# A change to a kernel

A Trainium2 kernel in Tile. Each change is traced through the code before it is run; then its result is given, and at the end why.

## The inputs

From the reference program:

~~~python
D_MODEL = 2048
BATCH = 1
SEQ = 256
DEPTH = 1
DEC_BATCH = 8
DEC_SEQ = 1
PAST_LEN = 2048
PAGE_SIZE = 128
POOL_WINDOWS = (2, 4, 8, 16)
N_POOL_GROUPS = len(POOL_WINDOWS)
POOL_GROUP_DIM = D_MODEL // 8
POOL_DIM = N_POOL_GROUPS * POOL_GROUP_DIM
POOL_BUF = max(POOL_WINDOWS) - 1
GDN_HEAD_DIM = 128
GDN_HEADS = D_MODEL // GDN_HEAD_DIM
GDN_DIM = GDN_HEADS * GDN_HEAD_DIM
QKV_DIM = 3 * GDN_DIM
CONV_WIDTH = 4
CONV_BUF = CONV_WIDTH - 1
CHUNK = 64
D_FF = -(-8 * D_MODEL // (3 * 256)) * 256
PLE_DIM = 256
EPS = 1e-6
POOL_OFF = 0
QKV_OFF = POOL_OFF + POOL_DIM
Z_OFF = QKV_OFF + QKV_DIM
A_OFF = Z_OFF + GDN_DIM
B_OFF = A_OFF + GDN_HEADS
GP_OFF = B_OFF + GDN_HEADS
GG_OFF = GP_OFF + D_MODEL
IN_COLS = GG_OFF + D_MODEL
kernel_name = "pool_gdn_gated_hybrid_step"
_drawn_inputs = setup_inputs
def setup_inputs(seed: int = 0) -> dict:
    key = jax.random.key(seed)
    ks = jax.random.split(key, 24)
    nrm = lambda k, s, sc: jax.random.normal(k, s, jnp.float32) * sc
    L = DEPTH
    u = jax.random.uniform(ks[10], (L, GDN_HEADS), jnp.float32)
    dt = jnp.exp(u * (math.log(0.1) - math.log(1e-3)) + math.log(1e-3))
    return {
        "x_prompt": nrm(ks[0], (BATCH, SEQ, D_MODEL), 1.0),
        "x_sample": nrm(ks[1], (DEC_BATCH, DEC_SEQ, D_MODEL), 1.0),
        "p_prompt": nrm(ks[2], (L, BATCH, SEQ, PLE_DIM), 1.0),
        "p_sample": nrm(ks[3], (L, DEC_BATCH, DEC_SEQ, PLE_DIM), 1.0),
        "state_pool": nrm(ks[4], (L, DEC_BATCH, POOL_BUF, POOL_DIM), 1.0),
        "state_conv": nrm(ks[5], (L, DEC_BATCH, CONV_BUF, QKV_DIM), 1.0),
        "state_ssm": nrm(ks[6], (L, DEC_BATCH, GDN_HEADS, GDN_HEAD_DIM, GDN_HEAD_DIM), 0.1),
        "norm_mix": 1.0 + nrm(ks[7], (L, D_MODEL), 0.02),
        "w_in": nrm(ks[8], (L, D_MODEL, IN_COLS), D_MODEL ** -0.5),
        "pool_w": nrm(ks[9], (L, N_POOL_GROUPS, POOL_GROUP_DIM, POOL_GROUP_DIM), POOL_GROUP_DIM ** -0.5),
        "pool_scale": 1.0 + nrm(ks[11], (L, POOL_DIM), 0.02),
        "conv_w": nrm(ks[12], (L, CONV_WIDTH, QKV_DIM), CONV_WIDTH ** -0.5),
        "a_log": jnp.log(jax.random.uniform(ks[13], (L, GDN_HEADS), jnp.float32, 1.0, 16.0)),
        "dt_bias": dt + jnp.log(-jnp.expm1(-dt)),
        "gdn_norm": 1.0 + nrm(ks[14], (L, GDN_HEAD_DIM), 0.02),
        "w_pool_up": nrm(ks[15], (L, POOL_DIM, D_MODEL), POOL_DIM ** -0.5),
        "w_gdn_up": nrm(ks[16], (L, GDN_DIM, D_MODEL), GDN_DIM ** -0.5),
        "w_o": nrm(ks[17], (L, D_MODEL, D_MODEL), D_MODEL ** -0.5),
        "norm_ffn": 1.0 + nrm(ks[18], (L, D_MODEL), 0.02),
        "w_gate_up": nrm(ks[19], (L, D_MODEL, 2 * D_FF), D_MODEL ** -0.5),
        "w_down": nrm(ks[20], (L, D_FF, D_MODEL), D_FF ** -0.5),
        "w_ple": nrm(ks[21], (L, PLE_DIM, D_MODEL), PLE_DIM ** -0.5),
        "w_ple_gate": nrm(ks[22], (L, D_MODEL, D_MODEL), D_MODEL ** -0.5),
        "norm_final": 1.0 + nrm(ks[23], (D_MODEL,), 0.02),
    }
def setup_inputs(seed=0):
    import zlib
    import numpy as np
    out = dict(_drawn_inputs(seed))
    spreads = {}
    factors = {'pool_scale': 6.626, 'gdn_norm': 8.0, 'norm_ffn': 4.567, 'norm_final': 2.884}
    for name, (base, spread) in spreads.items():
        noise = np.random.default_rng([zlib.crc32(name.encode()), seed]).standard_normal(out[name].shape)
        drawn = base * np.exp(spread * noise) if base else spread * noise
        out[name] = __import__('jax').numpy.asarray(drawn.astype(out[name].dtype))
    for name, factor in factors.items():
        out[name] = (out[name] * factor).astype(out[name].dtype)
    return out
~~~

## The kernel

This version passes the check below. Parts that the changes do not touch are left out, as marked.

~~~python
from contextlib import ExitStack
import concourse.bass as bass
import concourse.tile as tile
from concourse import mybir
from concourse.masks import make_identity
from concourse._compat import with_exitstack
F32 = mybir.dt.float32
F32R = mybir.dt.float32r
AF = mybir.ActivationFunctionType
ALU = mybir.AluOpType
AX = mybir.AxisListType
P = 128
TP = 256
NS = 8
NT = TP + NS
D = 2048
KT = D // P
H = 16
HD = 128
DFF = 5632
EPS = 1e-6
# ... lines 22 to 39 stand in the diff
        return None if ap is None else self.boxed(ap)
    def boxed(self, ap):
        dims = [tuple(d) for d in ap.ap]
        n = ap.tensor.name
        if "DRam" in type(ap.tensor).__name__ or len(dims) < 2:
            hi = ap.offset + sum(st * (k - 1) for st, k in dims)
            return n, 0, 1, ap.offset, hi + 1, None
        ps, np_ = dims[0]
        ps = ps or 1
        p0, lo = divmod(ap.offset, ps)
        hi = lo + sum(st * (k - 1) for st, k in dims[1:])
        return n, p0, p0 + np_, lo, hi + 1, dims
    def ready(self, b):
        t = 0.0
        for p0, p1, lo, hi, at in self.w.get(b[0], ()):
# ... lines 55 to 68 left out
    def cost(self, i, ins, out):
        kind, eng = type(i).__name__, str(i.engine).split(".")[-1]
        n = max([self.free(b) for b in ins + out if b] + [1])
        if kind == "InstMatmult":
            n = self.free(ins[0])
            mode = (i.tile_size, i.tile_position)
            r = "float32r" in str(i.ins[0].dtype)
            if i.is_transpose:
                t = max(n * 0.8333 + 2, 60)
            elif r:
                t = max(n * 0.4514 + 2.5, 107)
# ... lines 80 to 107 stand in the diff
            self.bb = self.nc.cur_bb.bb
        lst = self.nc.cur_bb.bb.instructions
        done = 0.0
        for k in range(self.seen, len(lst)):
            i = lst[k]
            eng = str(i.engine).split(".")[-1]
            if eng not in self.T or type(i).__name__.startswith("Bass"):
                continue
            ins = [b for b in map(self.box, i.ins) if b]
            out = [b for b in map(self.box, i.outs) if b]
            at = max([self.T[eng], floor] + [self.ready(b) for b in ins])
# ... lines 119 to 127 stand in the diff
                    self.wrote(b, end)
                if not store:
                    done = max(done, end)
                continue
            held, more = self.cost(i, ins, out)
            self.T[eng] = at + held
            end = at + held + more
# ... lines 135 to 139 left out
class Step:
    def __init__(self, ctx, tc, ins, outs):
# ... lines 142 to 144 left out
        ps = bass.MemoryType.PSUM
        self.cp = ctx.enter_context(tc.tile_pool(name="cp", bufs=1))
        self.big = ctx.enter_context(tc.tile_pool(name="big", bufs=6))
        self.wp = ctx.enter_context(tc.tile_pool(name="wp", bufs=4))
        self.ev = ctx.enter_context(tc.tile_pool(name="ev", bufs=4))
        self.accp = ctx.enter_context(tc.tile_pool(name="accp", bufs=4, space=ps))
# ... lines 151 to 168 stand in the diff
        return len(self.nc.cur_bb.bb.instructions)
    def pin(self):
        ins = self.nc.cur_bb.bb.instructions
        for k in range(self.npin, len(ins)):
            i = ins[k]
            e = str(i.engine)
            if type(i).__name__.startswith("Bass"):
# ... lines 176 to 187 left out
    def now(self):
        return self.model.T["PE"]
    def behind(self):
        T = self.model.T
# ... lines 192 to 200 stand in the diff
        if isinstance(c, tuple):
            return False, c[0]
        if c < -1:
# ... lines 204 to 209 stand in the diff
    def tick(self):
        self.note()
        for gen in list(self.paced):
            n = self.skip.get(id(gen), 1) - 1
            self.skip[id(gen)] = n
# ... lines 215 to 257 stand in the diff
    def e1(self, name, w=NT):
        return self.ev.tile([P, 16 + NT], F32, tag="e1", name=self.nm(name), bufs=8)[:, :w]
    def nm(self, s):
        self.n += 1
        return f"{s}_{self.n}"
    def B(self, name, dt=F32):
        return self.big.tile([P, KT * NT], dt, tag="B", name=self.nm(name))
    def B3(self, name, dt=F32):
# ... lines 266 to 272 stand in the diff
    def sub(self, out, a, b, eng=None):
        (eng or self.nc.vector).tensor_tensor(out=out, in0=a, in1=b, op=ALU.subtract)
    def mul(self, out, a, b, eng=None):
        (eng or self.nc.vector).tensor_tensor(out=out, in0=a, in1=b, op=ALU.mult)
    def stt(self, out, a, s, b, op0=ALU.mult, op1=ALU.add):
        self.nc.vector.scalar_tensor_tensor(out=out, in0=a, scalar=s, in1=b, op0=op0, op1=op1)
    def ts(self, out, a, s1, s2=None, op0=ALU.mult, op1=None, eng=None):
        kw = {} if op1 is None else {"op1": op1}
        (eng or self.nc.vector).tensor_scalar(out=out, in0=a, scalar1=s1, scalar2=s2, op0=op0, **kw)
    def act(self, out, a, f, **kw):
        self.nc.scalar.activation(out, a, f, **kw)
    def copy(self, out, a):
        self.nc.scalar.activation(out, a, AF.Copy)
    def scl(self, out, a, s):
        self.nc.scalar.activation(out, a, AF.Identity, scale=s)
    def dma(self, out, in_):
        self.nc.sync.dma_start(out, in_)
    def fast(self, out, in_):
        self.nc.scalar.dma_start(out, in_)
    def mm(self, out, lhsT, rhs, start=True, stop=True):
        self.nc.tensor.matmul(out, lhsT, rhs, start=start, stop=stop)
    def tr(self, out, in_):
        k = in_.shape[0]
        self.nc.tensor.transpose(out=out, in_=in_, identity=self.ident[:k, :k])
    def split(self, hi, lo, src):
        self.copy(hi, src)
        self.sub(lo, src, hi.bitcast(F32))
    def powr(self, out, in_, e):
        n = in_.shape[1]
        t = self.mhalf if e < 0 else self.phalf
        self.nc.gpsimd.tensor_tensor(out=out, in0=in_, in1=t[: in_.shape[0], :n], op=ALU.pow)
    def stream(self):
        i = self.i
        w_in = i["w_in"][0]
        def cols(src, r0, K, c0, n=512):
            for c in range(c0, c0 + n, 256):
                for k in range(0, K, KB):
                    yield src, r0 + k, min(KB, K - k), c, 256
        def wide(src, K, c0):
            for k in range(0, K, 2):
# ... lines 313 to 319 stand in the diff
                    yield from wi(1024 + part * D + hg * 512)
        yield from wi(9248)
        yield from wi(9248 + 512)
        yield from wi(9248 + 1024)
        yield from wi(0)
        yield from wi(512)
        yield from wi(11296)
# ... lines 327 to 346 left out
    def wload(self):
        a = next(self.strm, None)
        if a is None:
            return
        src, k0, nk, c0, n = a
        raw = self.wp.tile([P, 1024], F32, tag="wr", name=self.nm("wr"), bufs=3)[:, :nk * n]
        raw = raw.rearrange("p (k c) -> p k c", c=n)
        self.note()
        self.nc.sync.dma_start(raw, src[k0 * P:(k0 + nk) * P, c0:c0 + n].rearrange("(k p) c -> p k c", p=P))
        self.note(self.splits[-3] if len(self.splits) > 2 else 0.0)
        self.raws.append((raw, nk, n))
    def wsplit(self):
        self.note()
        raw, nk, n = self.raws.pop(0)
# ... lines 361 to 370 stand in the diff
                self.wload()
                if not self.raws:
                    break
            self.wsplit()
        while len(self.raws) < self.LD:
            n = len(self.raws)
            self.wload()
            if len(self.raws) == n:
                break
        return self.pre.pop(0)
# ... lines 381 to 393 stand in the diff
                        l = wl[:, kk, m * P:(m + 1) * P]
                        self.mm(accs[m], h, xh[:, k], start=(k == 0), stop=False)
                        self.mm(accs[m], h, xl[:, k], start=False, stop=False)
                        self.mm(accs[m], l, xh[:, k], start=False, stop=(k == K - 1))
                        if kk == 1 and nk > 2:
                            self.tick()
                    if k0 + nk == K:
                        evac(m0 + m, accs[m])
                    self.tick()
    def consts(self):
        nc, cp, i = self.nc, self.cp, self.i
# ... lines 405 to 412 left out
    def consts2(self):
        nc, cp, i = self.nc, self.cp, self.i
# ... lines 415 to 447 left out
        self.g_mix = lambda k: self.nm_col[:, k:k + 1]
    def params2(self):
        nc, i = self.nc, self.i
        rows = self.e4("prow")[:41, :P]
        for r, (nm, n) in zip((0, 16, 32, 40), (("norm_ffn", 16), ("norm_final", 16),
                                                ("pool_scale", 8), ("gdn_norm", 1))):
            src = i[nm] if len(i[nm].shape) == 1 else i[nm][0]
            self.dma(rows[r:r + n, :], src.rearrange("(k p) -> k p", p=P))
        yield -1
        pp = self.ps("prm")
        self.tr(pp[:, :41], rows)
        yield -1
        pc = self.cp.tile([P, 41], F32, name="pcol")
        nc.vector.tensor_copy(pc, pp[:, :41])
        self.g_ffn = lambda k: pc[:, k:k + 1]
        self.g_fin = lambda k: pc[:, 16 + k:17 + k]
        self.p_sc = lambda k: pc[:, 32 + k:33 + k]
        self.g_gdn = pc[:, 40:41]
    def conv_load(self):
        nc, i = self.nc, self.i
        self.crow = self.e4("crow")[:96, :2 * P].rearrange("r (j p) -> r j p", j=2)
        for j in range(2):
            self.dma(self.crow[:, j, :], i["conv_w"][0, 2 * j:2 * j + 2].rearrange("i (t p) -> (i t) p", p=P))
    def conv_state(self):
        nc, cp, i, o = self.nc, self.cp, self.i, self.o
        st = i["state_conv"][0]
        yield -9
        cpz = self.ps("cw")
        for j in range(2):
            self.tr(cpz[:, j * 96:(j + 1) * 96], self.crow[:, j, :])
        load = lambda r: self.dma(rows[r], st[:, r, :].rearrange("b (t p) -> t b p", p=P))
        rows = [self.e4("crows")[:48, :1024].rearrange("t (b p) -> t b p", b=NS)]
        load(0)
        yield -1
        self.cw = cp.tile([P, 4, 48], F32, name="cw")
        nc.vector.tensor_copy(self.cw.rearrange("p i t -> p (i t)"), cpz[:, :192])
        self.spre = cp.tile([P, 48, NS], F32, name="spre")
        yield -4
        for r in range(3):
            if r < 2:
                rows.append(self.e4("crows")[:48, :1024].rearrange("t (b p) -> t b p", b=NS))
                load(r + 1)
            p = self.ps("cst")[:, :384].rearrange("p (b t) -> p b t", b=NS)
            for b in range(NS):
                self.tr(p[:, b], rows[r][:, b])
            yield -1
            w = self.cw[:, r].unsqueeze(2).broadcast_to([P, 48, NS])
            pv = p.rearrange("p b t -> p t b")
            if r == 0:
                self.mul(self.spre, pv, w)
            else:
                tmp = self.e4("cstt")[:, :384].rearrange("p (t b) -> p t b", b=NS)
                self.mul(tmp, pv, w)
                self.add(self.spre, self.spre, tmp)
            if r < 2:
                yield -3
        self.dma(o["conv_s"][0, :, 0:2, :], i["state_conv"][0, :, 1:3, :])
    def load_x(self):
        i = self.i
        x = self.B("x")[:, :2 * D].rearrange("p (b d) -> p b d", b=2)
        xs = [self.e4("xs")[:NS, :1024] for _ in range(2)]
        for what in SEQ:
            if what == "w":
                self.wload()
            elif what == "n":
                self.params_load()
            elif what in (0, 1):
                self.dma(xs[what], i["x_sample"][:, 0, what * 1024:what * 1024 + 1024])
            else:
# ... lines 517 to 579 stand in the diff
            n = P if b < 2 else NS
            self.mm(p[:, b * P:b * P + n], r[:n, b:b + 1].broadcast_to([n, P]), self.ident[:n, :n])
        return p
    def decays(self):
        nc, cp, i = self.nc, self.cp, self.i
        pool = self.gw
        wv = lambda t: t[:, :KT * 32].rearrange("p (k c) -> p k c", k=KT)
        wab = wv(self.e4("wab"))
        self.dma(wab, i["w_in"][0, :, 9216:9248].rearrange("(k p) c -> p k c", p=P))
        alog = pool.tile([P, H], F32, name="alog", bufs=1)
        dtb = pool.tile([P, H], F32, name="dtb", bufs=1)
        self.dma(alog, i["a_log"][0:1, :].broadcast_to([P, H]))
        self.dma(dtb, i["dt_bias"][0:1, :].broadcast_to([P, H]))
        yield -1
# ... lines 594 to 608 stand in the diff
        pb = self.ps("abt")[:, :96].rearrange("p (b c) -> p b c", b=3)
        for b in range(3):
            n = P if b < 2 else NS
            self.tr(pb[:n, b], abf[:, b * P:b * P + n])
        yield -1
        for b in range(3):
            n = P if b < 2 else NS
# ... lines 616 to 670 left out
        gcT = pool.tile([96, P], F32, name="gcT", bufs=1)
        self.copy(gcT, gt)
        self.mul(dg[:, 1], idb, self.beta[:NS, 2, :].unsqueeze(2).broadcast_to([NS, H, NS]))
        self.ngc, self.gcT = ngc, gcT
# ... lines 675 to 680 left out
        self.copy(self.sc.rearrange("p a h b -> p (a h b)"), sp)
    def qkv(self, part, hg, dst, wide=None):
        nc, o = self.nc, self.o
        c0 = part * D + hg * 512
        tl = self.ev.tile([P, 44], F32, tag="tl", name=self.nm("tl"), bufs=2)
        tlv = tl.rearrange("p (t m) -> p m t", m=4)
        def evac(m, ps):
# ... lines 688 to 695 stand in the diff
                self.copy(tlv[:, m], u[:, 253:NT])
                if m == 3:
                    self.ready.add(("tl", part, hg))
            def b():
                tap(2)
                self.add(y[:, TP:NT], y[:, TP:NT], self.spre[:, j, :])
                tap(1)
                tap(0)
            def d():
# ... lines 705 to 712 stand in the diff
            yield self.at(tl)
            tp = self.ps("tlp")[:44, :P]
            self.tr(tp, tl)
            yield -1
            ts = self.ev.tile([44, P], F32, tag="tls", name=self.nm("tls"), bufs=2)
            self.copy(ts, tp)
# ... lines 719 to 725 left out
        for hh in range(2):
# ... lines 727 to 729 left out
    def gdn_room(self):
        sets = []
        for a in range(2):
            t = self.B("gset")
            cut = lambda n: t[:, n * 1024:(n + 1) * 1024]
            sets.append(dict(qk=cut(0).rearrange("p (h b c) -> p h b c", h=GH, b=2),
                             A=cut(1).rearrange("p (h b c) -> p h b c", h=GH, b=2),
                             Tt=cut(2).rearrange("p (a c) -> p a c", c=P),
                             Kt=cut(3).rearrange("p (h b c) -> p h b c", h=GH, b=2),
                             tm=t[:, 4096:4224]))
        t = self.B("gone")
        one = dict(at=t[:, 0:1024], tw=t[:, 1024:1536], V=t[:, 1536:2560], Tm=t[:, 2560:3584], X=t[:, 3584:4096])
        self.sets, self.one = sets, one
    def await_(self, flag):
        while flag not in self.ready:
            yield 0.1
    def gdn_a(self, hg, q, k):
        nc, gw = self.nc, self.gw
# ... lines 748 to 766 stand in the diff
            pm = self.ps("dmp").rearrange("p (j t) -> p j t", j=4)
            self.mm(pm, self.oner, rms[b], start=True, stop=False)
            self.mm(pm, self.idr, self.negr.unsqueeze(1).broadcast_to([P, 4, P]), start=False, stop=True)
            pms.append(pm)
        yield -1
        for b in range(2):
            for j in range(4):
                self.act(dm[:, j, b], pms[b][:, j], AF.Exp, bias=self.ngc[:, b * H + h0 + j:b * H + h0 + j + 1])
        yield 0.5
# ... lines 776 to 781 stand in the diff
                for hh in range(2):
                    h = 2 * g + hh
                    for b in range(2):
                        self.act(tm, pt[:, hh, b], AF.Square, accum_out=so[:, a, b, h:h + 1])
                if a == 0:
                    self.copy(Kt[:, 2 * g:2 * g + 2], pt)
# ... lines 788 to 808 left out
        for h in range(GH):
            pp = nxt
            for b in range(2):
                w = ws[:, b, h:h + 1]
                self.stt(qk[:, h, b], pp[:, b, 1], w, dm[:, h, b], ALU.mult, ALU.mult)
                self.stt(dm[:, h, b], pp[:, b, 0], w, dm[:, h, b], ALU.mult, ALU.mult)
            if h + 1 < GH:
# ... lines 816 to 821 stand in the diff
        two = self.one["tw"]
        tw = two[:, :256].rearrange("p (i l) -> p i l", i=32)
        twt = two[:, 256:].rearrange("p (l i) -> p l i", i=32)
# ... lines 825 to 849 left out
        self.gst[hg] = (A, srk, sse)
        yield -1
        self.ready.add(("inv", hg))
    def gdn_b(self, hg, q, k, v):
# ... lines 854 to 856 left out
        yield from self.await_((2, hg))
# ... lines 858 to 863 left out
        X = one["X"].rearrange("p (a c) -> p a c", c=64)
# ... lines 865 to 869 left out
        for a, src in enumerate((k, q, v)):
            self.copy(self.qkv_s[:, a, h0:h0 + GH], src[:, :, TP:NT])
        while hg not in self.gst:
# ... lines 873 to 876 left out
        for g in range(2):
            for hh in range(2):
                for b in range(2):
                    h = 2 * g + hh
                    self.scl(V[:, h, b], pt[:, hh, b], srk[:, b, h:h + 1])
# ... lines 882 to 887 stand in the diff
        yield -1
        sl = lambda i, n: slice(i * n, (i + 1) * n)
        px = self.ps("px").rearrange("p (a c) -> p a c", c=64)
        for e in (0, 2):
            E, O = sl(e, 32), sl(e + 1, 32)
            for a in range(G8):
                self.mm(px[O, a, 0:32], A[E, a, O], Tm[E, a, E])
# ... lines 895 to 899 left out
        py = self.ps("py").rearrange("p (a c) -> p a c", c=64)
# ... lines 901 to 913 left out
        lo, hi = slice(0, 64), slice(64, 128)
# ... lines 915 to 920 left out
        py = self.ps("py").rearrange("p (a c) -> p a c", c=64)
# ... lines 922 to 1002 left out
    def gdn_sample(self, pool):
# ... lines 1004 to 1069 left out
        for hg in range(4):
            self.tr(ksp[:96, hg], kst[:, hg].rearrange("p a n -> p (a n)"))
        yield -1
        ks = pool.tile([96, 4, P], F32R, name="ks")
        self.copy(ks, ksp[:96])
        kqp = [None]
        def kqmm(hg, h):
            while (hg, h) not in S:
# ... lines 1078 to 1084 stand in the diff
                    nc.tensor.matmul(kqp[0][32 * j:32 * j + wd, :P], kq[:, j, 16 * sl:16 * sl + wd],
                                     S[hg, h][:, 4 * (sl % 2) + j, :], start=(sl == 7), stop=(sl == 0),
                                     tile_position=(0, 32 * j))
        for h in order:
            yield -1
            yield from kqmm(0, h)
        yield -1
        for hg in range(4):
            cs = slice(hg * n32, (hg + 1) * n32)
# ... lines 1094 to 1120 left out
            rm = self.e4("rm", F32R)[:96, :NS * HD].rearrange("p (b e) -> p b e", b=NS)
# ... lines 1122 to 1155 left out
        self.powr(s3[:, 0:1], s3[:, 0:1], -0.5)
# ... lines 1157 to 1159 left out
        yield -1
        self.stt(ob, ob, self.g_gdn, pn, ALU.mult, ALU.mult)
        gv = self.go[:, :, TP:NT]
# ... lines 1163 to 1171 stand in the diff
            self.split(self.gh[:, j], self.gl[:, j], self.go[:, j])
            yield 0.35
    def pool_state(self):
        nc, i, o = self.nc, self.i, self.o
        rows = self.e4("sprow")[:120, :1024]
        self.dma(rows, i["state_pool"][0].rearrange("b r c -> (b r) c"))
        self.dma(o["pool_s"][0, :, 0:14, :], i["state_pool"][0, :, 1:15, :])
        yield -1
        pre = self.cp.tile([P, 8, NS], F32, name="ppre")
        for a in range(2):
            p = self.ps("spt")[:, :480].rearrange("p (t b r) -> p t b r", t=4, b=NS)
            for t in range(4):
                j = 4 * a + t
                self.tr(p[:, t].rearrange("p b r -> p (b r)"), rows[:, j * P:(j + 1) * P])
            yield -1
            for t in range(4):
                j = 4 * a + t
                nc.vector.tensor_reduce(pre[:, j], p[:, t, :, 16 - WIN[j // 2]:], axis=AX.X, op=ALU.add)
            yield 0.5
        self.ppre = pre
    def mixer(self):
        nc, i, o = self.nc, self.i, self.o
        pre = self.ppre
# ... lines 1195 to 1198 left out
        dh = db[:, :8 * NT].rearrange("p (k t) -> p k t", t=NT)
        dl = db[:, 8 * NT:].rearrange("p (k t) -> p k t", t=NT)
        for a in range(2):
            tl = self.ev.tile([P, 92], F32, tag="ptl", name=self.nm("ptl"), bufs=1)
            def evac(m, ps, tl=tl, a=a):
                j = 4 * a + m
# ... lines 1205 to 1211 stand in the diff
                    if m == 3:
                        self.ready.add(("ptl", a))
                    src, sh = up, 1
                    while sh < w:
                        dst = self.e1("sw", 16 + TP)
                        lo = 2 * sh - 1
                        self.add(dst[:, lo:], src[:, lo:16 + TP], src[:, lo - sh:16 + TP - sh])
                        src, sh = dst, 2 * sh
# ... lines 1220 to 1234 left out
            def tail(tl=tl, a=a):
# ... lines 1236 to 1241 left out
                ts = self.ev.tile([92, P], F32, tag="pts", name=self.nm("pts"), bufs=1)
                self.copy(ts, tp)
                yield -1
                cs = slice(512 * a, 512 * a + 512)
# ... lines 1246 to 1249 left out
        def mix():
            for g in range(4):
# ... lines 1252 to 1254 left out
                for m in range(2):
                    acc = self.accp.tile([P, 512], F32, tag="acc", name=self.nm("pacc"))[:, :NT]
                    for k in range(2):
# ... lines 1258 to 1262 left out
                        self.mm(acc, ls, dh[:, j], start=False, stop=(k == 1))
                    jo = 2 * g + m
                    self.scl(self.ph[:, jo], acc, self.p_sc(jo))
                    self.stt(self.pl[:, jo], acc, self.p_sc(jo), self.ph[:, jo].bitcast(F32), ALU.mult, ALU.subtract)
                    self.tick()
        return mix
    def gate(self, sg=None):
# ... lines 1270 to 1277 stand in the diff
        sg = self.pend[mg] if mg < 3 else self.gate()
        def evac(m, ps):
            self.mul(self.m1[:, 4 * mg + m], ps, sg[:, m])
        self.gemm(8, self.ph, self.pl, evac)
    def merge_gdn(self, mg):
        if mg == 3:
            self.main += [self.p_rows(), self.resid()]
        def evac(m, ps):
            j = 4 * mg + m
            mj = self.m1[:, j]
            sg = self.gg[:, j]
# ... lines 1289 to 1301 left out
        self.xh = self.B3("xnh", F32R)
        self.xl = self.B3("xnl", F32R)
# ... lines 1304 to 1390 left out
    def ple(self):
# ... lines 1392 to 1416 left out
        last = []
        for mg in range(4):
            sg = self.e4("sgp").rearrange("p (m t) -> p m t", m=4)
# ... lines 1420 to 1440 left out
        rc = [self.accp.tile([P, 512], F32, tag="acc", name=self.nm("acc")) for _ in range(3)]
# ... lines 1442 to 1449 left out
        for c in range(4):
            cs = slice(c * 512, (c + 1) * 512)
            for b in range(2):
                if b:
                    self.scl(y[:, b, cs], y[:, b, cs], r[:, b:b + 1])
                else:
                    self.ts(y[:, b, cs], y[:, b, cs], r[:, b:b + 1])
                self.dma(o["y_p"][0, b * P:(b + 1) * P, cs], y[:, b, cs])
        for c in range(2):
            self.ts(ys[c], ys[c], r[:NS, 2:3])
            self.dma(o["y_s"][:, 0, c * 1024:(c + 1) * 1024], ys[c])
# ... lines 1461 to 1475 stand in the diff
            for hg in range(4):
# ... lines 1477 to 1492 stand in the diff
            self.main.append(self.gdn_sample(sm))
            mix = self.mixer()
            self.gg = self.B3("gg")
# ... lines 1496 to 1514 left out
        self.room = 4.0
# ... lines 1516 to 1528 left out
def kernel(**inputs):
# ... lines 1530 to 1535 left out
    arrays, ins, outs = {}, {}, {}
    for name in _INS:
        a = _np.ascontiguousarray(inputs[name])
        arrays[f"in_{name}_dram"] = a
        ins[name] = nc.dram_tensor(f"in_{name}_dram", a.shape, _mybir.dt.from_np(a.dtype), kind="ExternalInput").ap()
    for i, (name, shape) in enumerate(_OUTS):
        outs[name] = nc.dram_tensor(f"out_{i}_dram", shape, F32, kind="ExternalOutput").ap()
# ... lines 1543 to 1546 left out
~~~

## The check

Each version is built for the chip and then run in the instruction-level simulator with its race detector on. The run must end, and the outputs must be finite and agree with the reference within bounds. A version can fail by a data race, a semaphore race, a deadlock, NaN or inf, wrong values, a read of memory that it has not written, or a refusal by the build. The simulator fills memory that was never written with NaN and refuses most reads of bytes that still belong to an earlier tile. Tile gives a tile its slot at its first write; tiles of one tag take their slots in the order in which the code first writes them, while other ready work may be reordered; a deadlock over slots is found when the kernel is built.

## Change 1, to the kernel above

~~~diff
--- before.py
+++ after.py
@@ -22,18 +22,17 @@
 WIN = (2, 4, 8, 16)
 KB = 4
 JS = 2
-NL = 5
-SEQ = ("n", "w", (0, 256), 0, (256, 512), (512, 768), "w", (768, 1024), (1024, 1280), "w",
-       (1280, 1536), 1, (1536, 2048))
+SEQ = ("n", (0, 256), 0, (256, 512), (512, 768), (768, 1024), "w", (1024, 1280), 1, (1280, 1536),
+       (1536, 2048), "w", "w")
 GH = 4
 class Model:
     SETS = {"Exp": "e", "Silu": "s", "Sigmoid": "g"}
     def __init__(self, nc):
         self.nc, self.seen, self.bb = nc, 0, None
         self.T = {e: 0.0 for e in ("PE", "DVE", "Activation", "Pool", "SP")}
-        self.ring = {}
+        self.ring = 0.0
         self.w = {}
-        self.mode, self.table = None, None
+        self.mode, self.table, self.pos = None, None, None
         self.last = {}
     def box(self, x):
         ap = getattr(x, "bass_ap", None)
@@ -80,28 +79,33 @@
             else:
                 t = 2 * max(n * 0.8333 + 4, 60)
             size = i.tile_size
-            if size not in (None, (128, 128)):
-                t /= min(4, 128 // min(size))
+            if size not in (None, (128, 128)) and i.tile_position != self.pos:
+                t = max(t / 4, 30)
+            self.pos = i.tile_position
             if size != self.mode:
                 t += 90
                 self.mode = size
             return t / 1e3, 0.30
+        ptr = kind == "InstTensorScalarPtr" or len([x for x in i.ins if hasattr(x, "bass_ap")]) > 2
         if eng == "DVE":
-            fast = kind in ("InstTensorCopy",) and not any(bass.MemoryType.PSUM in str(x) for x in (i.ins[0],))
-            return n / (1.92 if fast else 0.96) / 1e3 + 0.09, 0.15
+            return n / 960 + 0.16 + 0.06 * ptr, 0.15
         if eng == "Activation":
-            t = n / 1200 + 0.20
+            t = n / 1200 + 0.19
             if len([x for x in i.ins if hasattr(x, "bass_ap")]) > 1:
-                t += 0.09
+                t += 0.07
             if len(i.outs) > 1:
                 t += 0.2
             f = self.SETS.get(str(getattr(i, "func", "")).split(".")[-1])
             if f and f != self.table:
                 self.table = f
                 t += 1.3
-            return t, 0.10
+            return t, 0.15
         if eng == "Pool":
-            return 0.26 + 0.0022 * n, 0.10
+            if "Memset" in kind:
+                return 0.1 + 0.0009 * n, 0.1
+            if "pow" in str(getattr(i, "op", "")):
+                return 1.65, 0.1
+            return 0.45 + 0.0014 * n, 0.10
         return 0.05, 0.05
     def run(self, floor=0.0):
         if self.nc.cur_bb.bb is not self.bb and self.bb is None:
@@ -119,9 +123,11 @@
             if type(i).__name__ == "InstDMACopy":
                 self.T[eng] = at + 0.06
                 n = max(self.free(b) * (b[2] - b[1]) for b in ins + out) * 4
-                end = max(self.ring.get(eng, 0.0), at) + n / 320e3
-                self.ring[eng] = end
-                end += 2.6
+                end = max(self.ring, at) + n / 320e3
+                self.ring = end
+                end += 2.3
+                if eng == "Activation" and n > 200000:
+                    end += 7.0
                 store = out and out[0][5] is None and out[0][0].startswith("out_")
                 self.stored = end if store else getattr(self, "stored", 0.0)
                 for b in out:
@@ -151,18 +157,19 @@
         self.psp = ctx.enter_context(tc.tile_pool(name="psp", bufs=4, space=ps))
         self.dp = ctx.enter_context(tc.tile_pool(name="dp", bufs=2, space=bass.MemoryType.DRAM))
         self.n = 0
-        self.gst = {}
+        self.gst, self.held, self.kept, self.cur = {}, {}, {}, None
+        self.epoch = 0
         self.lanes, self.paced, self.skip = [], [], {}
         self.post = []
         self.ready = set()
         self.main = []
         self.wait = 0.0
-        self.room = 6.0
+        self.room = 3.0
         self.model = Model(nc)
         self.npin, self.lastof = 0, {}
         self.strm = self.stream()
         self.raws, self.pre = [], []
-        self.LA, self.LD, self.LM = 1, 2, 3
+        self.LA, self.LD = 1, 2
         self.nsp = 0
         self.splits = []
     def count(self):
@@ -192,9 +199,14 @@
         return max(T["DVE"], T["Activation"]) - T["PE"] > self.room
     def step(self, gen):
         self.note()
+        self.held.pop(id(gen), None)
+        last, self.cur = self.cur, gen
         c = next(gen, None)
+        self.cur = last
         t = self.note()
         if c is None:
+            self.held.pop(id(gen), None)
+            self.kept.pop(id(gen), None)
             return True, 0.0
         if c == "stored":
             return False, self.model.stored + 0.5
@@ -204,6 +216,9 @@
             self.skip[id(gen)] = -c
             return False, 0.0
         return False, (0.0 if c > 0 else t)
+    def room_for(self, gen):
+        other = sum(n for g, n in self.held.items() if g not in (id(gen), id(None)))
+        return other + sum(n for g, n in self.kept.items() if g != id(None)) <= 2
     def at(self, ap):
         self.note()
         return (self.model.ready(self.model.boxed(ap)),)
@@ -215,43 +230,44 @@
             if n <= 0 and self.step(gen)[0]:
                 self.paced.remove(gen)
         n = 0
-        while self.main and self.wait <= self.now and not self.behind() and n < 4:
+        while (self.main and self.wait <= self.now and not self.behind() and n < 4
+               and self.room_for(self.main[0])):
             done, self.wait = self.step(self.main[0])
             if done:
                 self.main.pop(0)
             n += 1
-        for group in (self.lanes, self.post):
+        for group in (self.post, self.lanes):
             for lane in list(group):
                 n = 0
-                while lane[1] <= self.now and not self.behind() and n < 4:
+                while lane[1] <= self.now and not self.behind() and n < 4 and self.room_for(lane[0]):
                     done, lane[1] = self.step(lane[0])
                     if done:
                         group.remove(lane)
                         break
                     n += 1
-    def then(self, *fns):
+    def then(self, *fns, bank=False):
         def chain():
             for fn in fns[:-1]:
                 fn()
                 yield -1
             fns[-1]()
-        self.post.append([chain(), 0.0])
+        self.post.append([chain(), 0.0, self.epoch, bank])
     def lane(self, gen):
         self.lanes.append([gen, 0.0])
+    def force(self):
+        for gen in list(self.paced):
+            if self.step(gen)[0]:
+                self.paced.remove(gen)
+        for group in (self.post, self.lanes):
+            for chain in list(group):
+                if self.step(chain[0])[0]:
+                    group.remove(chain)
+        if self.main and self.step(self.main[0])[0]:
+            self.main.pop(0)
     def drain(self):
         self.note()
         while self.post or self.lanes or self.main or self.paced:
-            for gen in list(self.paced):
-                if self.step(gen)[0]:
-                    self.paced.remove(gen)
-            for chain in list(self.post):
-                if self.step(chain[0])[0]:
-                    self.post.remove(chain)
-            for lane in list(self.lanes):
-                if self.step(lane[0])[0]:
-                    self.lanes.remove(lane)
-            if self.main and self.step(self.main[0])[0]:
-                self.main.pop(0)
+            self.force()
         self.wait = 0.0
     def e4(self, name, dt=F32):
         return self.ev.tile([P, 4 * NT], dt, tag="e4", name=self.nm(name))
@@ -266,7 +282,9 @@
         return self.B(name, dt).rearrange("p (k t) -> p k t", t=NT)
     def L3(self, name):
         return self.late.tile([P, KT, NT], F32R, tag="L", name=self.nm(name), bufs=1)
-    def ps(self, name):
+    def ps(self, name, keep=False):
+        held = self.kept if keep else self.held
+        held[id(self.cur)] = held.get(id(self.cur), 0) + 1
         return self.psp.tile([P, 512], F32, tag="ps", name=self.nm(name))
     def add(self, out, a, b, eng=None):
         (eng or self.nc.vector).tensor_tensor(out=out, in0=a, in1=b, op=ALU.add)
@@ -313,7 +331,7 @@
                 yield src, k, 2, c0, 512
         wi = lambda c0: cols(w_in, 0, KT, c0)
         for hg in range(4):
-            for part in (1, 0, 2, 3):
+            for part in (1, 0, 3, 2):
                 if part == 1 and hg == 0:
                     yield from wide(w_in, KT, 1024 + D)
                 else:
@@ -361,10 +379,13 @@
         hi, lo = (self.wp.tile([P, 1024], F32R, tag=t, name=self.nm(t))[:, :nk * n].rearrange("p (k c) -> p k c", c=n)
                   for t in ("wh", "wl"))
         self.nsp += 1
-        self.split(hi, lo, raw)
+        self.copy(hi, raw)
+        T = self.model.T
+        spare = T["Pool"] + 1.0 < T["DVE"] and T["DVE"] - T["PE"] > 1.5
+        self.sub(lo, raw, hi.bitcast(F32), self.nc.gpsimd if spare else None)
+        self.npool = getattr(self, "npool", 0) + spare
         self.pre.append((hi, lo))
         self.splits.append(self.note(self.now))
-        self.LA = min(self.LA + (self.nsp > NL), self.LM)
     def wblock(self):
         while len(self.pre) < self.LA:
             if not self.raws:
@@ -381,13 +402,24 @@
     def gemm(self, K, xh, xl, evac, wide=None):
         M, KS = (2, KB) if wide is None else (4, 2)
         for m0 in range(0, 4, M):
+            self.epoch += 1
+            bank = [c for c in self.post if c[3]]
+            for c in [c for c in self.post if c[2] < self.epoch - 1 or c in bank[:len(bank) - 2]]:
+                while not self.step(c[0])[0]:
+                    pass
+                self.post.remove(c)
             accs = [self.accp.tile([P, 512], F32, tag="acc", name=self.nm("acc"))[:, :NT] for _ in range(M)]
             for k0 in range(0, K, KS):
                 nk = min(KS, K - k0)
                 wh, wl = self.wblock()
-                if wide is not None:
-                    wide(k0 + nk)
                 for m in range(M):
+                    if wide is not None:
+                        if m % 2 == 0 and k0 + 4 + m // 2 < K:
+                            self.htile(k0 + 4 + m // 2)
+                        elif (m == 1 or k0 > 7) and m % 2 and len(self.pre) < 3:
+                            if not self.raws:
+                                self.wload()
+                            self.wsplit()
                     for kk in range(nk):
                         k = k0 + kk
                         h = wh[:, kk, m * P:(m + 1) * P]
@@ -517,63 +549,55 @@
                 c = slice(*what)
                 self.dma(x[:, :, c], i["x_prompt"][0, :, c].rearrange("(b p) d -> p b d", p=P))
         return x, xs
-    def xpose(self, x, xs, k):
-        t = self.ps("xt")[:, :NT]
-        for b in range(2):
-            self.tr(t[:, b * P:(b + 1) * P], x[:, b, k * P:(k + 1) * P])
-        c = (k % 8) * P
-        self.tr(t[:, TP:NT], xs[k // 8][:, c:c + P])
-        return t
     def input_norm(self, x, xs):
         nc = self.nc
         ssq = self.cp.tile([P, 3, 4], F32, name="ssq")
         nc.vector.memset(ssq, 0.0)
+        self.xt = self.B3("xT")
+        sqj = self.e4("sqj")
+        self.xd = self.dp.tile([P, KT, NT], F32, tag="xd", name="xd", bufs=1)
+        for c in range(4):
+            for k in range(4 * c, 4 * c + 4):
+                t = self.ps("xt")[:, :NT]
+                for b in range(2):
+                    self.tr(t[:, b * P:(b + 1) * P], x[:, b, k * P:(k + 1) * P])
+                cc = (k % 8) * P
+                self.tr(t[:, TP:NT], xs[k // 8][:, cc:cc + P])
+                if k % 4 == 3:
+                    nc.vector.tensor_copy(self.xt[:, k], t)
+                else:
+                    self.copy(self.xt[:, k], t)
+                if k % 4 == 1:
+                    cs = slice(c * 512, c * 512 + 512)
+                    xc = (c % 2) * 512
+                    self.act(sqj[:, :512], x[:, 0, cs], AF.Square, accum_out=ssq[:, 0, c:c + 1])
+                    self.stt_sum(sqj[:, 512:1024], x[:, 1, cs], ssq[:, 1, c:c + 1])
+                    self.stt_sum(sqj[:NS, 512:1024], xs[c // 2][:, xc:xc + 512], ssq[:NS, 2, c:c + 1])
+        r = self.cp.tile([P, 3], F32, name="rin")
+        nc.vector.tensor_reduce(r, ssq, axis=AX.X, op=ALU.add)
+        self.ts(r, r, 1.0 / D, EPS, ALU.mult, ALU.add)
+        self.powr(r, r, -0.5)
+        p = self.spread_rows(r)
+        self.rx = self.e1("rx")
+        self.copy(self.rx, p)
         self.hh = self.B3("hh", F32R)
         self.hl = self.B3("hl", F32R)
-        sqj = self.e4("sqj")
-        xt = self.B3("xT")
-        self.xd = self.dp.tile([P, KT, NT], F32, tag="xd", name="xd", bufs=1)
-        def keep(k, t):
-            self.copy(xt[:, k], t)
-        def tile_(k):
-            t = self.xpose(x, xs, k)
-            self.scl(self.hh[:, k], t, self.g_mix(k))
-            self.stt(self.hl[:, k], t, self.g_mix(k), self.hh[:, k].bitcast(F32), ALU.mult, ALU.subtract)
-            return t
-        def squares(c):
-            cs = slice(c * 512, c * 512 + 512)
-            self.act(sqj[:, :512], x[:, 0, cs], AF.Square, accum_out=ssq[:, 0, c:c + 1])
-            xc = (c % 2) * 512
-            self.act(sqj[:NS, :512], xs[c // 2][:, xc:xc + 512], AF.Square, accum_out=ssq[:NS, 2, c:c + 1])
-            nc.vector.scalar_tensor_tensor(out=sqj[:, 512:1024], in0=x[:, 1, cs], scalar=1.0, in1=x[:, 1, cs],
-                                           op0=ALU.mult, op1=ALU.mult, accum_out=ssq[:, 1, c:c + 1])
-        ts = [tile_(k) for k in range(2)]
-        yield -1
-        for k, t in enumerate(ts):
-            keep(k, t)
-        for j in range(1, 8):
-            for k in (2 * j, 2 * j + 1):
-                t = tile_(k)
-                yield -1
-                keep(k, t)
-            if 1 <= j <= 4:
-                squares(j - 1)
-            if j == 5:
-                r = self.cp.tile([P, 3], F32, name="rin")
-                nc.vector.tensor_reduce(r, ssq, axis=AX.X, op=ALU.add)
-                self.ts(r, r, 1.0 / D, EPS, ALU.mult, ALU.add)
-                self.powr(r, r, -0.5)
-            if j == 6:
-                p = self.spread_rows(r)
-            if j > JS:
-                yield -1
-            if j == 6:
-                self.rx = self.cp.tile([P, NT], F32, name="rx")
-                self.copy(self.rx, p)
-            if j > JS:
-                yield -1
-        yield -1
-        self.dma(self.xd, xt)
+    def stt_sum(self, out, a, acc):
+        self.nc.vector.scalar_tensor_tensor(out=out, in0=a, scalar=1.0, in1=a, op0=ALU.mult, op1=ALU.mult,
+                                            accum_out=acc)
+    def htile(self, k):
+        t = self.e1("xn")
+        self.stt(t, self.xt[:, k], self.g_mix(k), self.rx, ALU.mult, ALU.mult)
+        self.split(self.hh[:, k], self.hl[:, k], t)
+        if k == KT - 1:
+            self.dma(self.xd, self.xt)
+    def until(self, flag):
+        while flag not in self.ready:
+            for lane in [c for c in self.lanes if c[0].__name__ in ("decays", "gdn_a")]:
+                if self.step(lane[0])[0]:
+                    self.lanes.remove(lane)
+            if self.main and self.step(self.main[0])[0]:
+                self.main.pop(0)
     def spread_rows(self, r):
         p = self.ps("rb")[:, :NT]
         for b in range(3):
@@ -594,15 +618,17 @@
         wabh, wabl = wv(self.e4("wabh", F32R)), wv(self.e4("wabl", F32R))
         self.split(wabh, wabl, wab)
         yield -1
-        pa = self.ps("ab")[:32, :NT]
+        pa = self.ps("ab", True)[:32, :NT]
+        xh, xl = self.hh, self.hl
         for k in range(KT):
-            self.mm(pa, wabh[:, k], self.hh[:, k], start=(k == 0), stop=False)
-            self.mm(pa, wabh[:, k], self.hl[:, k], start=False, stop=False)
-            self.mm(pa, wabl[:, k], self.hh[:, k], start=False, stop=(k == KT - 1))
+            self.mm(pa, wabh[:, k], xh[:, k], start=(k == 0), stop=False)
+            self.mm(pa, wabh[:, k], xl[:, k], start=False, stop=False)
+            self.mm(pa, wabl[:, k], xh[:, k], start=False, stop=(k == KT - 1))
             if k % 4 == 3:
                 yield 0.3
         abf = self.e1("abf")[:32]
-        self.mul(abf, pa, self.rx[:32])
+        nc.vector.tensor_copy(abf, pa)
+        self.kept.clear()
         ab = self.e1("ab", 96).rearrange("p (a c) -> p a c", a=3)
         nc.vector.memset(ab, 0.0)
         yield -1
@@ -688,8 +714,7 @@
             j = part * KT + hg * 4 + m
             y = dst[:, m]
             w = lambda r: self.cw[:, r, j:j + 1]
-            u = self.e1("u")
-            self.mul(u, ps, self.rx)
+            u = ps
             tap = lambda r: self.stt(y[:, 3 - r:TP], u[:, 0:TP - 3 + r], w(r), y[:, 3 - r:TP])
             def a():
                 self.scl(y, u, w(3))
@@ -705,8 +730,9 @@
                 self.act(y, y, AF.Silu)
                 if m == 3:
                     self.ready.add((part, hg))
-            self.then(a, b, d)
+            self.then(a, b, d, bank=True)
         self.gemm(KT, self.hh, self.hl, evac, wide)
+        self.LA = 3
         def tail():
             while ("tl", part, hg) not in self.ready:
                 yield -1
@@ -748,19 +774,20 @@
         h0 = hg * GH
         G8 = 2 * GH
         yield from self.await_("gc")
+        if hg:
+            yield from self.await_(("pre", hg - 1))
         if hg > 1:
             yield from self.await_(("gdn", hg - 2))
         st = self.sets[hg % 2]
         qk, dm, Tt, Kt, tm = (st[n] for n in ("qk", "A", "Tt", "Kt", "tm"))
         col = lambda b: slice(b * P, (b + 1) * P)
         small = lambda n, sh: gw.tile(sh, F32, tag=n, name=self.nm(n), bufs=2)
-        rms = []
+        gm = self.e4("gm", F32R)[:96, :1024].rearrange("p (b j t) -> p b j t", b=2, j=4)
+        rms = [gm[:, b] for b in range(2)]
         for b in range(2):
-            rm = self.e4("gm", F32R)[:96, :512].rearrange("p (j t) -> p j t", j=4)
             c = b * H + hg * 4
-            self.mul(rm, self.gcT.unsqueeze(1).broadcast_to([96, 4, P]),
+            self.mul(rms[b], self.gcT.unsqueeze(1).broadcast_to([96, 4, P]),
                      self.dmask[:, c:c + 4].unsqueeze(2).broadcast_to([96, 4, P]), nc.gpsimd)
-            rms.append(rm)
         yield -1
         pms = []
         for b in range(2):
@@ -776,6 +803,7 @@
         so = small("so", [P, 2, 2, GH])
         for a, src in enumerate((k, q)):
             yield from self.await_((1 - a, hg))
+            yield self.at(src)
             for g in range(2):
                 pt = self.four_t(src, g)
                 yield -1
@@ -816,6 +844,7 @@
                 nxt = prods(h + 1)
             yield 0.9
         A = dm.rearrange("p h b c -> p (h b) c")
+        self.ready.add(("pre", hg))
         if hg:
             yield from self.await_(("inv", hg - 1))
         at = self.one["at"].rearrange("p (s c) -> p s c", s=32)
@@ -882,6 +911,7 @@
             if g == 0:
                 pt = self.four_t(v, 1)
                 yield -1
+        self.ready.add(("v", hg))
         yield from self.await_(("inv", hg))
         yield self.at(Tt)
         nc.vector.transpose(out=Tm.rearrange("p a c -> p (a c)"), in_=Tt.rearrange("p a c -> p (a c)"))
@@ -1078,7 +1108,8 @@
                 yield -1
             yield self.at(S[hg, h])
             if h == order[0]:
-                kqp[0] = self.ps("kqp")
+                self.kept.clear()
+                kqp[0] = self.ps("kqp", True)
             for sl in (2 * h + 1, 2 * h):
                 wd = 32 if sl == 7 else 16
                 for j in range(4):
@@ -1163,9 +1194,7 @@
         self.mul(gv, gv, ob.rearrange("p (h b) -> p h b", h=H))
     def zgate(self, g):
         def evac(m, ps):
-            h = 4 * g + m
-            self.mul(self.go[:, h], ps, self.rx)
-            self.act(self.go[:, h], self.go[:, h], AF.Silu)
+            self.act(self.go[:, 4 * g + m], ps, AF.Silu)
         self.gemm(KT, self.hh, self.hl, evac)
     def split_o(self):
         for j in range(KT):
@@ -1205,7 +1234,7 @@
                 w = WIN[j // 2]
                 up = self.e1("up", 16 + NT)
                 nc.gpsimd.memset(up[:, 0:16], 0.0)
-                self.mul(up[:, 16:], ps, self.rx)
+                self.copy(up[:, 16:], ps)
                 box = {}
                 def p0():
                     self.copy(tl.rearrange("p (t m) -> p m t", m=4)[:, m], up[:, 16 + 241:])
@@ -1270,8 +1299,7 @@
         if sg is None:
             sg = self.e4("sg").rearrange("p (m t) -> p m t", m=4)
         def evac(m, ps):
-            self.mul(sg[:, m], ps, self.rx)
-            self.act(sg[:, m], sg[:, m], AF.Sigmoid)
+            self.act(sg[:, m], ps, AF.Sigmoid)
         self.gemm(KT, self.hh, self.hl, evac)
         return sg
     def merge_pool(self, mg):
@@ -1461,15 +1489,15 @@
     def run(self):
         tc = self.tc
         x, xs = self.load_x()
-        self.conv_load()
         self.consts()
         self.params()
+        self.input_norm(x, xs)
         self.consts2()
         self.wsplit()
-        start = self.input_norm(x, xs)
-        next(start)
-        self.paced += [start, self.conv_state()]
-        self.go = self.B3("go")
+        for k in range(4):
+            self.htile(k)
+        self.conv_load()
+        self.paced.append(self.conv_state())
         self.qkv_s = self.cp.tile([P, 3, H, NS], F32, name="qkv_s")
         with tc.tile_pool(name="gw", bufs=2) as gw:
             self.gw = gw
@@ -1477,16 +1505,22 @@
                 q = gw.tile([P, 4, NT], F32, tag="q", name=self.nm("q"), bufs=2)
                 k = gw.tile([P, 4, NT], F32, tag="k", name=self.nm("k"), bufs=2)
                 v = gw.tile([P, 4, NT], F32, tag="v", name=self.nm("v"), bufs=1)
-                self.qkv(1, hg, k, (lambda n: None) if hg == 0 else None)
+                self.qkv(1, hg, k, True if hg == 0 else None)
                 if hg == 0:
-                    self.lane(self.decays())
-                    self.main += [self.params2(), self.pool_state()]
-                    self.gdn_room()
+                    self.lanes.insert(0, [self.decays(), 0.0])
+                if hg == 1:
+                    self.main.insert(0, self.params2())
                 self.lane(self.gdn_a(hg, q, k))
                 self.qkv(0, hg, q)
+                if hg == 0:
+                    self.go = self.B3("go")
+                    self.gdn_room()
+                self.zgate(hg)
+                if hg:
+                    self.until(("v", hg - 1))
                 self.qkv(2, hg, v)
                 self.main.append(self.gdn_b(hg, q, k, v))
-                self.zgate(hg)
+            self.main.append(self.pool_state())
             self.pend = [self.gate() for _ in range(3)]
             self.drain()
         with tc.tile_pool(name="sm", bufs=1) as sm:
~~~

### Trace

1. The hunks, in order:
   - `SEQ` is reordered and `NL` goes. `Model.ring` becomes a float and the cost formulas change.
   - `held`, `kept` and `room_for` count `ps` tiles. `then` takes `bank`. `force` is factored out of `drain`.
   - The stream order of parts becomes (1, 0, 3, 2).
   - `wsplit` may place its subtract on Pool. `gemm` flushes posts by epoch and, when `wide`, emits `htile`.
   - `input_norm` is now a plain function. `rx` moves from `cp` to tag `e1`, and `hh`/`hl` hold normalised x.
   - `decays`, `qkv`, `zgate`, `mixer` and `gate` lose their multiplication by `rx`.
   - `gdn_a` uses one `gm` tile of 1024 columns and awaits `("pre", hg-1)`; `gdn_b` raises `("v", hg)`.
   - `run` is reordered: `gdn_room`, `go`, `params2` and `pool_state` are later, and `until` is new.

2. Loads. `SEQ` covers columns 0-256, 256-512, 512-768, 768-1024, 1024-1280, 1280-1536 and 1536-2048, so all of `x` is written, and both `xs` halves are. Three `"w"` entries leave three raws against `bufs=3` of `wr`. The first `wsplit` is traced before the fourth `wload`, so a slot frees.

3. Stream order. Part 3 starts at 1024 + 3·2048 = 7168, which is `Z_OFF`. The code now calls `qkv(1)`, `qkv(0)`, `zgate`, `qkv(2)`, matching (1, 0, 3, 2). The gates at 9248 follow in both.

4. Is each `hh[:, k]` written before it is read? `run` calls `htile` for 0 to 3. In the wide gemm, m = 0 and m = 2 give `htile(k0+4)` and `htile(k0+5)`: k0=0 writes 4 and 5, k0=6 writes 10 and 11, k0=10 writes 14 and 15, k0=12 is stopped by `k0 + 4 + m // 2 < K`. Block k0 reads k0 and k0+1, always written earlier. `decays` enters the lanes only after `qkv(1, 0)`, with all 16 done.

5. Is the scaling applied exactly once? `htile` computes xt · g_mix · rx and splits it. Printed consumers now take the PSUM result as is: `u = ps`, `copy(up[:, 16:], ps)`, Silu, Sigmoid, and `tensor_copy(abf, pa)`. `xT` still keeps raw transposed x, and `xd` is stored after tile 15. The values agree.

6. Does `rx` in `e1` (8 slots) block the `xn` tiles? `rx` is read until `htile(15)`. Slots come from a free pool, and every `xn` frees after its own copy and subtract. Seven slots therefore circulate while `rx` keeps one, so no cycle forms.

7. Tag `B`, six slots: x, xT, hh, hl first. `x` is last read in `input_norm`, `xT` by the `xd` store. Then go, two gset and gone join hh and hl: six live. It fits.

8. Norm operands. `stt_sum` gives VectorE two SBUF inputs that are the same access, hence the same start quadrant. `ssq` is zeroed, so rows 8 to 127 of column 2 are finite. `powr` now runs before `consts2`; whether `mhalf` is made in `consts` is in left-out lines. `g_mix` is first used in `htile`, after `consts2`.

9. The conv taps now read PSUM. `scl(y, u, w(3))` is ScalarE from PSUM; `tap` has in0 in PSUM and in1 `y` in SBUF. The Trainium skill's PSUM page allows one PSUM tensor input per VectorE instruction, so this is legal. Pool touches no accumulator. The Pool subtract in `wsplit` reads and writes only SBUF.

10. Can the four `accp` banks run out, now that chains hold them? The wide gemm takes four and posts four chains. At the next `gemm`, `bank[:len(bank) - 2]` finishes the first two, freeing two banks for M = 2. At each later m0, at most two bank chains remain beside two new accumulators. For `zgate` after `qkv(0)`, its second epoch finishes chains older than `epoch - 1`. Readers are traced before the third pair needs a slot.

11. Do those chains find `cw` and `spre`? `conv_state` steps at ticks 1, 10, 11, 15, 16, 19, 20, 23 and 24. `cw` exists at tick 11 and `spre` is complete at 24. The wide gemm has 8·4 = 32 ticks, and the first evac comes before tick 29. That closes.

12. `wh`/`wl`, four slots each. The wide branch splits only while `len(self.pre) < 3`, so 3 waiting plus 1 in use is 4. Later `LA = 3` leaves the same bound.

13. Can `until(("v", hg-1))` spin? It steps `decays`, `gdn_a` and `main[0]`, not posts. `gdn_b(0)` awaits `(2, 0)`; those chains were flushed by the epochs of `qkv(1,1)` and `qkv(0,1)`. `gdn_b` needs `gst`, supplied by `gdn_a(0)`, whose q flag was likewise flushed. `gdn_a(2)` awaits `("gdn", 0)`, ahead in the serial `main`. It ends. For `v` with `bufs=1`, `ready.add(("v", hg))` follows both `four_t` reads, so the old v is released without needing the new one.

14. `ps`, four slots: `room_for` admits a step when others hold at most 2. `until` and `force` bypass it, so a fifth tile may be requested; the printed holders' evacuations are on ScalarE or VectorE and do not wait for that fifth tile. No cycle shows. `gm` needs 1024 of 1056 columns, and one e4 tile replaces two. With three `pend` gates holding e4, `sprow` uses the fourth and releases it.

15. Names created late. `gdn_a(0)` becomes a lane before `qkv(0, 0)`, yet `self.sets` is set by `gdn_room` after it. It is protected only if `gc` is not raised during those 32 ticks, roughly 23 µs of gemm work plus 48 decays matmuls. `decays` first awaits a 262 KB load, a split and a long chain; the line raising `gc` is left out. Similarly `params2` enters at hg 1: the insertion comes after `qkv(1, 1)`, so `gdn_b(0)` can step before it. Any use of `g_gdn` there is hidden and would be near its end.

16. Space: `rx` leaves `cp` (1056 bytes per partition) and no tag grows, so SBUF use falls.

17. No printed line gives a fault. The riskiest new access is the accumulator held in PSUM by the tap chains, closed by `bank[:len(bank) - 2]` and the epoch rule. What remains is the trace-time order of `self.sets`, `g_gdn` and `mhalf`, resting on left-out lines. The forecast is that the check passes.

Verdict before the run: it passes the check (chance of passing: 73 in 100).

### Result

The version passed the check. It also gave the right result on a Trainium2 chip.

## Why change 1 passed

A near version deadlocked:

~~~text
DeadlockException: Deadlock detected!
Tile acc_102_661 (needed by I-667, InstMatmult from kernel.py::311) is waiting for a slot of tag 'acc' of pool 'accp' (bufs=4); all of that tag's slots are held by acc_42_286, acc_43_287, acc_44_288, acc_45_289.
Tile wh_99_636 (needed by I-638, InstActivation from kernel.py::303) is waiting for a slot of tag 'wh' of pool 'wp' (bufs=4); all of that tag's slots are held by wh_86_560, wh_91_584, wh_93_600, wh_97_620.
Tile wr_108_743 (needed by I-744, InstDMACopy from kernel.py::373) is waiting for a slot of tag 'wr' of pool 'wp' (bufs=3); all of that tag's slots are held by wr_104_663, wr_105_665, wr_96_612.
[cut]
~~~

From that version to this one:

~~~diff
--- before.py
+++ after.py
@@ -417,5 +417,5 @@
                         if m % 2 == 0 and k0 + 4 + m // 2 < K:
                             self.htile(k0 + 4 + m // 2)
-                        elif m == 1 or (m == 3 and k0 > 7):
+                        elif (m == 1 or k0 > 7) and m % 2 and len(self.pre) < 3:
                             if not self.raws:
                                 self.wload()
~~~

The tightest place is the `wh` tag, four slots, filled ahead of use in the wide `gemm`. With `(m == 1 or k0 > 7) and m % 2 and len(self.pre) < 3`, a split leaves at most three waiting pairs beside the one in use. From the pair split in `run`, the waiting count after each block is 1 through k0=6, then 2 at k0=8 and 3 at k0=10, 12 and 14.

The near version's `elif m == 1 or (m == 3 and k0 > 7)` has no such cap: the counts become 2, 3, 4 and 5 over those last four blocks. Thirteen pairs are split and eight consumed, so the thirteenth needs a slot while the ninth to twelfth hold all four. A slot frees only when the next `gemm` reads the ninth.

The message fits: `wh_99_636` waits behind `wh_86_560`, `wh_91_584`, `wh_93_600` and `wh_97_620`, likely those four. `acc_102_661`, likely the next `gemm`'s first accumulator, waits for `acc_42_286` to `acc_45_289`, whose evacuations likely stand behind the blocked `InstActivation` I-638; that link is not printed. `wr_108_743` waiting fits the same stall. The rule comes from the message: a tile waits while all its tag's slots are held.

The trace in hindsight. Step 12 decided the slot question, with "3 waiting plus 1 in use is 4"; it did not run the blocks to show that the cap binds, which it does at m = 3 of k0=12 and k0=14. Step 10 closed the `accp` side, and step 11's ticks 1, 10, 11, 15, 16, 19, 20, 23, 24 recount correctly. Step 15 (`self.sets`, `g_gdn`) and step 8 (`mhalf`) rested on left-out lines; the pass settles that these names existed when used in this build, and the separate chip run gave the right result. Step 14's "No cycle shows" was likewise partly unseen; the successful build settles it for this trace order.

To carry over. When a change prefetches weight tiles inside a loop, count produced minus consumed at every block against the tag's slots, including tiles that only the next `gemm` will release.
